# A change to a kernel

A Trainium2 kernel in raw Bass. Each change is traced through the code before it is run; then its result is given, and at the end why.

## The inputs

From the reference program:

~~~python
D_MODEL = 1024
BATCH = 1
SEQ = 256
DEPTH = 2
GRID_W = 64
CTX_LEN = 256
NORM_EPS = 1e-6
ROPE_BASE = 10000.0
Q_BLOCK = 128
MLA_HEADS = 6
MLA_Q_RANK = 256
MLA_KV_RANK = 128
MLA_NOPE = 64
MLA_ROPE = 32
MLA_V = 64
MLA_WIDTH = MLA_HEADS * MLA_V
MLA_SCALE = (MLA_NOPE + MLA_ROPE) ** -0.5
SWA_HEADS = 6
SWA_KV_HEADS = 2
SWA_REP = SWA_HEADS // SWA_KV_HEADS
SWA_HEAD_DIM = 64
SWA_WINDOW = 128
SWA_WIDTH = SWA_HEADS * SWA_HEAD_DIM
SWA_SCALE = SWA_HEAD_DIM ** -0.5
CONV_CH = 256
CONV_K = 3
MIX_WIDTH = MLA_WIDTH + SWA_WIDTH + CONV_CH
IN_SPLITS = (MLA_Q_RANK, MLA_KV_RANK, MLA_ROPE, SWA_WIDTH, SWA_KV_HEADS * SWA_HEAD_DIM, SWA_KV_HEADS * SWA_HEAD_DIM, CONV_CH, CONV_CH, CONV_CH)
IN_WIDTH = sum(IN_SPLITS)
N_EXPERTS = 16
EXPERT_FF = 512
EC_CAPACITY_FACTOR = 2
N_MOD = 6
HEAD_DIM = 64
N_HEADS = 4
MIX_WIDTH_2 = N_HEADS * HEAD_DIM
N_BRANCH = 4
MASK_VALUE = -1e30
SB_QBLOCK = 128
RWKV_DECAY_LORA = 64
RWKV_AAA_LORA = 64
RWKV_MV_LORA = 32
RWKV_GATE_LORA = 128
def setup_inputs(seed=0):
    out = dict(first_inputs(seed))
    for name, value in second_inputs(seed + 1).items():
        if name != "x":
            out[name + "_2"] = value
    return out
def setup_inputs(seed=0):
    import zlib
    import numpy as np
    out = dict(_drawn_inputs(seed))
    spreads = {}
    factors = {'norm1_g': 2.764,
     'mla_q_norm_g': 8.0,
     'mla_kv_norm_g': 8.0,
     'swa_sink': 64.0,
     'norm2_g': 3.036,
     'rwkv_k_k_2': 6.447,
     'rwkv_gn_w_2': 6.118,
     'rwkv_gn_b_2': 6.445,
     'rwkv_v0_2': 5.288,
     'hgrn_gn_g_2': 6.519,
     'norm2_g_2': 2.851,
     'final_g_2': 8.002}
    for name, (base, spread) in spreads.items():
        noise = np.random.default_rng([zlib.crc32(name.encode()), seed]).standard_normal(out[name].shape)
        drawn = base * np.exp(spread * noise) if base else spread * noise
        out[name] = jnp.asarray(drawn.astype(out[name].dtype))
    for name, factor in factors.items():
        out[name] = (out[name] * factor).astype(out[name].dtype)
    return out
~~~

## The kernel

This version passes the check below. Parts that the changes do not touch are left out, as marked.

~~~python
import numpy as np
import concourse.bass as bass
from concourse import mybir
from contextlib import ExitStack
from itertools import chain, islice
F32 = mybir.dt.float32
U32 = mybir.dt.uint32
ALU = mybir.AluOpType
ACT = mybir.ActivationFunctionType
AX = mybir.AxisListType.X
P = 128
D = 1024
KD = D // P
# ... lines 14 to 17 left out
L = 2
H1 = 6
NE, CAP, FF = 16, 32, 512
# ... lines 21 to 26 left out
RING = 3
# ... lines 28 to 123 left out
class Signals:
# ... lines 125 to 127 left out
    def sem(self, kind):
        kind = family(kind)
        if kind not in self.sems:
            self.sems[kind] = self.ctx.enter_context(self.nc.semaphore(f"{self.engine}_{kind}"))
# ... lines 132 to 148 left out
def program(nc, A, out, book):
    ctx = ExitStack()
    with ctx:
# ... lines 152 to 157 left out
        loaded = [sem(f"slot_loaded_{i}") for i in range(RING + 7)]
# ... lines 159 to 162 left out
        ring = sb("ring", RING * SLOT)
# ... lines 164 to 176 left out
        n_first = N_FIRST + L * (2 * 576 + 768 + KD * NE + 12)
# ... lines 178 to 214 left out
        holder = [None] * 8
        def got(*key):
            return (scalar if ("scalar",) + key in book.old else vector).at(*key)
        def take(pe, *key):
            if key[0] == "hgrn_scores":
                b = 6 + key[-1]
            elif key[0] == "mods_rows":
                b = 7
            elif key[0] == "tokens":
                b = 4 + 2 * key[1] + key[2]
            elif key == ("mean", "final2"):
                b = 3
            else:
                b = turn[0] % rotating[0]
                turn[0] += 1
            if holder[b]:
                pe.wait_ge(*got(*holder[b]))
                if holder[b][0] == "expert_down":
                    pe.wait_ge(*vector.at(*holder[b]))
            holder[b] = key
            book.new[("bank",) + key] = b
            return banks[b]
        def keep_busy(pe, n):
            b = take(pe, "idle", turn[0])
            for _ in range(2 * n):
                mm(b[:, 0:2 * P], ones, cst[:, 0:2 * P], 0, 1)
            holder[(turn[0] - 1) % rotating[0]] = None
        def bank(*key):
            return banks[book.old.get(("bank",) + key, 0)]
        def join(me, eng, tag):
            me.close(tag)
            for s in (tensor, scalar, vector):
                value = s.closed(tag)
                if value:
                    eng.wait_ge(*value)
        stream, used, first_block = [], {}, [True]
        CONST_SLOT, STORE_SLOT, SPARE_SLOT, TAIL_SLOT, TOKEN_SLOT, DOWN_SLOT, GATHER_SLOT = range(RING, RING + 7)
        FREED = (SPARE_SLOT, TAIL_SLOT, TOKEN_SLOT)
        FREE_FROM = {(STORE_SLOT, 1): ("heads_done", 0), (STORE_SLOT, 2): ("heads_done", 1), (GATHER_SLOT, 1): ("heads_done", 0),
                     (SPARE_SLOT, 1): ("heads", 1), (TAIL_SLOT, 1): ("heads_done", 1), (TOKEN_SLOT, 1): ("heads_done", 1)}
        holds, holder_before, fills, home = [None] * (RING + 7), [], [], []
        def settle(homes):
            n = len(home)
            best = min(homes, key=lambda a: -1 if holds[a] is None else holds[a])
            home.append(best)
            holder_before.append(holds[best])
            fills.append(sum(a == best for a in home))
            holds[best] = n
        def w_chunk(src, k, n):
            stream.append((src.rearrange("(k p) n -> p k n", p=P), k, n))
            settle([*range(RING)] + [CONST_SLOT] * first_block[0])
        def expert_homes(l, e):
            return [*range(RING), CONST_SLOT, *(() if l < L - 1 else FREED if e else (SPARE_SLOT,))]
        def run_chunk(l, e, src, k, n, homes=None):
            stream.append((src.rearrange("(p k) n -> p k n", p=P), k, n))
            settle(homes or expert_homes(l, e))
        IN1 = [(1312, 1824), (928, 1312), (0, 416), (416, 928)]
        IN2 = [(0, 512), (512, 768), (1792, 2304), (2304, 2560), (768, 1280), (1280, 1792), (2560, 3072), (3072, 3584)]
        ADA_FIRST = 4
        ADA_LATE = 12
        ADA_CUT = (ADA_FIRST, 6)
        ADA_AT = ((12, 14, 16, 18, 20, 22), (1, 3, 5, 7, 9, 11))
        def ada_slot(l, i):
            return ADA_AT[l].index(i) + l * ADA_CUT[1] if i in ADA_AT[l] else None
        def all_heads(l):
            return head_list(l, 0) + (head_list(l, 1) if l < L - 1 else [])
        def ada_after(l, c):
            return range(ADA_FIRST + 2 * c, ADA_FIRST + 2 * c + 2) if l == 0 else ()
        def ada_chunk(l, i):
            w_chunk(A["ada_w"][l, :, i * 512:(i + 1) * 512], KD, 512)
        last_expert, ffn_at, first_block[0] = [], [], True
        for i in range(ADA_FIRST):
            ada_chunk(0, i)
        for l in range(L):
            for c, (a, b) in enumerate(IN1):
                w_chunk(A["w_in"][l, :, a:b], KD, b - a)
                for i in ada_after(l, c):
                    ada_chunk(0, i)
            for i in (range(ADA_CUT[1]), range(ADA_CUT[1], ADA_LATE))[l]:
                ada_chunk(1, i)
# ... lines 295 to 301 stand in the diff
            last_expert.append(len(stream) - 1)
        first_block[0] = False
        for l in range(L):
            for a, b in IN2:
                w_chunk(A["w_in_2"][l, :, a:b], KD, b - a)
            for i in range(2):
                for br in range(4):
                    a = 3584 + br * D + i * 512
                    w_chunk(A["w_in_2"][l, :, a:a + 512], KD, 512)
            for i in range(2):
                w_chunk(A["w_branch_2"][l].rearrange("b k n -> (b k) n")[:, i * 512:(i + 1) * 512], 8, 512)
            for i in range(2):
                w_chunk(A["w_out_2"][l, :, i * 512:(i + 1) * 512], KD, 512)
            ffn_at.append(len(stream))
            for i in range(6):
                n = min(512, DFF - i * 512)
                w_chunk(A["w_ffn_gate_2"][l, :, i * 512:i * 512 + n], KD, n)
                w_chunk(A["w_ffn_up_2"][l, :, i * 512:i * 512 + n], KD, n)
# ... lines 320 to 325 stand in the diff
            return dst.rearrange("p (h b) n -> p h b n", h=src.shape[1]) if len(src.shape) == 4 else dst
        STORE_AT, DOWN_AT = 12288, 21512
        def slot(n):
            src, k, w = stream[n]
            if home[n] == GATHER_SLOT:
                return arena[:, 0:2 * SLOT].rearrange("p (k a n) -> p k a n", k=KD, a=2)[:, :, 1, :]
            base = {CONST_SLOT: cst[:, N_START:N_START + SLOT], STORE_SLOT: arena[:, STORE_AT:STORE_AT + SLOT],
                    SPARE_SLOT: arena[:, AR1:AR1 + SLOT], TAIL_SLOT: arena[:, AR1 + SLOT:AR1 + 2 * SLOT],
                    TOKEN_SLOT: arena[:, SLOT:2 * SLOT], DOWN_SLOT: arena[:, DOWN_AT:DOWN_AT + NF * P]}
            flat_ = base[home[n]] if home[n] in base else ring[:, home[n] * SLOT:(home[n] + 1) * SLOT]
            return flat_[:, 0:k * w].rearrange("p (k n) -> p k n", k=k)
        at = [0]
        def next_weights(pe):
            n = at[0]
            at[0] += 1
            pe.wait_ge(loaded[home[n]], 16 * fills[n])
            return slot(n)
        def chunk_read():
            book.new[("used", at[0] - 1)] = tensor.last
        eps, warmed = stat[:, 100:101], stat[:, 102:103]
        stage = arena[:, 12288:12672].rearrange("p (s c) -> p s c", c=P)
        xtok = arena[:, 8192:8192 + 4096].rearrange("p (s j d) -> p s j d", s=2, j=2)
        sink_row = stat[0:1, 128:152]
        TURNS = ((0, P), (1, rows - P), (2, 16))
        def turn_rows_tensor(pe, s, n):
            b = take(pe, "turned", s)
            PE.transpose(b[:, 0:n], stage[0:n, s, :], ident[0:n, 0:n]).then_inc(*tensor.mark("turned", s))
        def start_tensor(pe):
            pe.wait_ge(const_loaded, 16)
            pe.wait_ge(cond_loaded, 32)
            turn_rows_tensor(pe, *TURNS[2])
            pe.wait_ge(tokens_loaded, 32)
            for s in (1, 0):
                for k in range(KD):
                    b = take(pe, "streams", s, k)
                    for j in range(2):
                        last = PE.transpose(b[:, j * P:(j + 1) * P], xtok[:, s, j, k * P:(k + 1) * P], ident)
                    last.then_inc(*tensor.mark("streams", s, k))
            pe.wait_ge(*scalar.at("cond"))
            rows_tensor(pe, 0, 0)
            pe.wait_ge(vec_loaded, 48)
            turn_rows_tensor(pe, *TURNS[0])
            for i in range(1, ADA_FIRST - 1):
                rows_tensor(pe, 0, i)
            mean_tensor(pe, T2, ("n1", 0))
            rows_tensor(pe, 0, ADA_FIRST - 1)
            ada_tensor(pe, 0, ADA_FIRST - 1)
            pe.wait_ge(rest_loaded, 16 * len(rest_list))
            turn_rows_tensor(pe, *TURNS[1])
            b = take(pe, "sinks")
            mm(b[:, 0:12], ones[0:1, :], sink_row[:, 0:12], 0, 1).then_inc(*tensor.mark("sinks"))
        def start_vector(dve):
            V.memset(eps, EPS).then_inc(*vector.mark("chain"))
            V.memset(no_sums, 0.0).then_inc(*vector.mark("no_sums"))
            V.memset(cond32, 0.0).then_inc(*vector.mark("turned_cond"))
            dve.wait_ge(*tensor.at("turned", 2))
            V.tensor_copy(stat[:, 64:80], bank("turned", 2)[:, 0:16]).then_inc(*vector.mark("turned", 2))
            for k in range(KD):
                dve.wait_ge(*tensor.at("streams", 0, k))
                V.tensor_copy(x[:, k, 0:S], bank("streams", 0, k)[:, 0:S]).then_inc(*vector.mark("streams", 0, k))
            dve.wait_ge(*tensor.at("turned", 0))
            V.tensor_copy(vec[:, 0:P], bank("turned", 0)[:, 0:P]).then_inc(*vector.mark("turned", 0))
            dve.wait_ge(*vector.now("turned"))
            def modulate():
                for i in range(ADA_FIRST):
                    ada_vector(dve, 0, i)
                modulation_vector(dve, 0, "norm1_g", 8)
            unit_vector(dve, T2, ("n1", 0), ahead=modulate)
            dve.wait_ge(*tensor.at("turned", 1))
            V.tensor_copy(vec[:, P:rows], bank("turned", 1)[:, 0:rows - P]).then_inc(*vector.mark("turned", 1))
            V.memset(sinkb, -NEG).then_inc(*vector.mark("chain"))
            dve.wait_ge(*vector.now("chain"))
            dve.wait_ge(*tensor.at("sinks"))
            V.tensor_scalar(sinkb[:, :, 6:12], bank("sinks")[:, 0:12].rearrange("p (l n) -> p l n", l=L), -1.0, None, ALU.mult)\
             .then_inc(*vector.mark("sinks"))
        def start_scalar(act):
            act.wait_ge(*vector.at("turned", 2))
            act.wait_ge(*vector.at("turned_cond"))
            SC.activation(cond32[:, :, COND_AT:COND_AT + 2], stat[:, 64:80].rearrange("p (s k) -> p k s", s=2), ACT.Silu).then_inc(*scalar.mark("cond"))
            for k in range(KD):
# ... lines 406 to 958 left out
        xgs = [arena[:, 0:n * 4096].rearrange("p (k e c) -> p k e c", k=KD, e=NE) for n in (2, 1)]
# ... lines 960 to 963 left out
        sel = [[[a.rearrange("p (e c) -> p e c", e=NE) for a in pair] for pair in both]
# ... lines 965 to 1022 left out
        def between_vector(dve, l, n):
# ... lines 1024 to 1027 left out
            if n == LAST_GATHER:
                dve.wait_ge(*tensor.at("xg", l, NS - 1, KD - 1, 1))
                for s in range(NS):
                    for j in range(2):
                        V.tensor_tensor(sel[l][s][j], sel[l][s][j], aff[:, j, s, :].unsqueeze(2).broadcast_to((P, NE, CAP)), ALU.mult)\
# ... lines 1033 to 1116 left out
        def moe_tensor(pe, l):
# ... lines 1118 to 1120 left out
            def route(s, ks):
                sl = slice(s * S, (s + 1) * S)
                for k in ks:
                    pe.wait_ge(*got("normed", ("n2", l, s), k))
                    last = mm(routed[0:NE, sl], rtr[:, l, k, :], h[:, k, sl], k, KD)
# ... lines 1126 to 1139 left out
            for j in range(2):
                for s in range(NS):
                    o = 32 * j + 16 * s
                    last = PE.transpose(b[:, o:o + 16], logits[:, s * S + j * P:s * S + (j + 1) * P], ident[0:NE, 0:NE])
# ... lines 1144 to 1165 left out
            for e in range(NE):
                expert_tensor(pe, l, e)
            pe.wait_ge(*scalar.at("expert_down", l, NE - 1))
            pe.wait_ge(*vector.at("expert_down", l, NE - 1))
# ... lines 1170 to 1176 left out
        def moe_vector(dve, l):
# ... lines 1178 to 1184 left out
            out_vector(dve, logits[:, 0:NS * S], bank("router", l)[0:NE, 0:NS * S], "router", l)
# ... lines 1186 to 1188 left out
            a, wide_mx = aff[:, :, 0:NS, :], mx.unsqueeze(3).broadcast_to((P, 2, NS, NE))
# ... lines 1190 to 1218 left out
            for e in range(NE):
# ... lines 1220 to 1226 left out
        def moe_scalar(act, l):
# ... lines 1228 to 1242 left out
            for e in range(NE):
# ... lines 1244 to 1842 left out
        def together(*mixers, filler=None, later=None):
            live = list(mixers)
            while live:
                for m in list(live):
# ... lines 1847 to 1850 left out
        def together_scalar(*mixers, filler, later):
            live = list(mixers)
            while live:
                steps, alone = len(live), len(live) == 1
                for m in list(live):
# ... lines 1856 to 2350 left out
        for name, n in VECS:
            r, a = vcol[name], A[name]
# ... lines 2353 to 2359 left out
        rest_list = vec_list[3:] + [(sink_row[:, 0:12], A["swa_sink"].rearrange("a b -> (a b)").rearrange("(o n) -> o n", o=1))]
        late_list = [(cst1, A["consts"][:, N_BOTH:N_BOTH + N_FIRST - N_WINDOW]),
                     (window, A["consts"][:, N_BOTH + N_FIRST - N_WINDOW:N_BOTH + N_FIRST])]
        second_list = []
        for l in range(L):
            late_list += [
                (uq[:, l], A["mla_w_uq"][l].rearrange("(k p) n -> p k n", p=P)),
                (ukv[:, l], A["mla_w_ukv"][l]),
                (rtr[:, l], A["router_w"][l].rearrange("(k p) n -> p k n", p=P)),
            ]
            second_list += [
                (wa2[0:64, l], A["rwkv_w2_2"][l]),
                (wa2[64:128, l], A["rwkv_a2_2"][l]),
                (g2w[:, l], A["rwkv_g2_2"][l]),
            ]
        third_list = [(cst[:, N_START:N_BOTH], A["consts"][:, N_START:N_BOTH])]
        second_list += [(v1w, A["rwkv_v1_2"][0].rearrange("(k p) n -> p k n", p=P)), (v2w[0:32, :], A["rwkv_v2_2"][0])]
        def loads_scalar(act):
            act.dma_start(cst[:, 0:N_START], A["consts"][:, 0:N_START]).then_inc(const_loaded, 16)
            act.dma_start(stage[0:8, 2, :], A["c"].rearrange("a (r c) -> (a r) c", c=P)).then_inc(cond_loaded, 16)
            act.dma_start(stage[8:16, 2, :], A["c_ctx"].rearrange("(r c) -> r c", c=P)).then_inc(cond_loaded, 16)
            for s, name in ((1, "ctx"), (0, "x")):
                act.dma_start(xtok[:, s], A[name][0].rearrange("(j p) d -> p j d", p=P)).then_inc(tokens_loaded, 16)
            for dst, src in vec_list[0:3]:
                act.dma_start(dst, src).then_inc(vec_loaded, 16)
            for dst, src in rest_list:
                act.dma_start(dst, src).then_inc(rest_loaded, 16)
        def late_loads_sync(sp):
            for dst, src in late_list:
                sp.dma_start(dst, src).then_inc(late_loaded, 16)
        def second_loads_sync(sp):
            for dst, src in second_list:
                sp.dma_start(dst, src).then_inc(second_loaded, 16)
        with nc.Block() as block:
            @block.tensor
            def _(pe):
                turn[0], at[0], rotating[0] = 0, 0, 7
                start_tensor(pe)
                tensor.close("start")
                for l in range(L):
                    hybrid_tensor(pe, l)
                    moe_tensor(pe, l)
                join(tensor, pe, "block1")
                for l in range(L):
                    mixer_tensor(pe, l)
                    ffn_tensor(pe, l)
                    join(tensor, pe, ("ffn", l))
            @block.vector
            def _(dve):
                start_vector(dve)
                join(vector, dve, "start")
                for l in range(L):
                    hybrid_vector(dve, l)
                    moe_vector(dve, l)
                join(vector, dve, "block1")
                for l in range(L):
                    mixer_vector(dve, l)
                    ffn_vector(dve, l)
                dve.wait_ge(*scalar.at("mean", "final2"))
                V.reciprocal(token_scale, token_scale).then_inc(*vector.mark("token_scale"))
                dve.wait_ge(*vector.now("token_scale"))
                for j in range(2):
                    dve.wait_ge(*tensor.at("tokens", j, 0))
                    V.tensor_scalar(otok[:, j, 0:512], bank("tokens", j, 0)[:, :], token_scale[:, j:j + 1], None, ALU.mult)\
                     .then_inc(*vector.mark("tokens", j, 0))
            @block.scalar
            def _(act):
                loads_scalar(act)
                act.wait_ge(const_loaded, 16)
                start_scalar(act)
                join(scalar, act, "start")
                for l in range(L):
                    hybrid_scalar(act, l)
                    moe_scalar(act, l)
                join(scalar, act, "block1")
                for l in range(L):
                    mixer_scalar(act, l)
                    ffn_scalar(act, l)
                out_scalar(act, token_scale, bank("mean", "final2")[:, 0:2], "mean", "final2", func=ACT.Sqrt, scale=1.0 / D, bias=eps)
                act.wait_ge(*vector.at("token_scale"))
                for j in range(2):
                    out_scalar(act, otok[:, j, 512:1024], bank("tokens", j, 1)[:, :], "tokens", j, 1, scale=token_scale[:, j:j + 1])
            @block.sync
            def _(sp):
                def load(n):
                    sp.dma_start(load_slot(n), stream[n][0]).then_inc(loaded[home[n]], 16)
# ... lines 2446 to 2452 stand in the diff
                        for s in (tensor, scalar, vector):
                            value = s.closed(FREE_FROM[home[n], fills[n]])
                            if value:
                                sp.wait_ge(*value)
                    if home[n] == DOWN_SLOT:
                        sp.wait_ge(*vector.at("raw", ("m2", int(n > ffn_at[1])), KD - 1))
                    load(n)
                    if n == LATE_AT:
                        late_loads_sync(sp)
                    if n == SECOND_AT:
                        second_loads_sync(sp)
                    if n == last_expert[L - 1] + 2:
                        wait_used(max(m for m in range(n + 1) if home[m] == CONST_SLOT))
                        for dst, src in third_list:
                            sp.dma_start(dst, src).then_inc(second_loaded, 16)
                for j in range(2):
                    sp.wait_ge(*vector.at("tokens", j, 0))
                    sp.wait_ge(*scalar.at("tokens", j, 1))
                    sp.dma_start(out[0, j * P:(j + 1) * P, :], otok[:, j]).then_inc(stored, 16)
                sp.wait_ge(stored, 32)
            @block.gpsimd
            def _(pool):
                sum_pool(pool, T2, ("n1", 0))
                for l in range(L):
                    for s in range(2 if l < L - 1 else 1):
                        sum_pool(pool, S, ("n2", l, s))
                    sum_pool(pool, T2 if l < L - 1 else S, after_moe(l))
                pool.wait_ge(second_loaded, 16 * (len(second_list) + len(third_list)))
                for l in range(L):
                    rwkv_pool(pool, l)
                    sum_pool(pool, S, ("m2", l))
                    if l < L - 1:
                        sum_pool(pool, S, after_ffn(l))
_INS = ["x", "c", "ctx", "c_ctx", "ada_w", "ada_b", "norm1_g", "w_in", "mla_q_norm_g", "mla_w_uq", "mla_kv_norm_g",
        "mla_w_ukv", "swa_sink", "conv_w", "w_o", "norm2_g", "router_w", "exp_w_gate", "exp_w_up", "exp_w_down",
        "final_norm_g", "norm1_g_2", "w_in_2", "rwkv_mu_2", "rwkv_w0_2", "rwkv_w2_2", "rwkv_a0_2", "rwkv_a2_2",
        "rwkv_g2_2", "rwkv_k_k_2", "rwkv_k_a_2", "rwkv_r_k_2", "rwkv_gn_w_2", "rwkv_gn_b_2", "rwkv_v0_2",
        "rwkv_v1_2", "rwkv_v2_2", "hgrn_lb_logits_2", "hgrn_gn_g_2", "w_branch_2", "w_out_2", "norm2_g_2",
        "w_ffn_gate_2", "w_ffn_up_2", "w_ffn_down_2", "final_g_2"]
def kernel(**inputs):
    import concourse.bacc as _bacc
    from concourse.bass_utils import run_bass_kernel_spmd as _run
    arrays = {f"in_{name}": np.ascontiguousarray(inputs[name]) for name in _INS}
    arrays["consts"] = CONST
    book = Book()
    for _ in range(2):
        nc = _bacc.Bacc("TRN2", target_bir_lowering=False, num_devices=1)
        A = {n.removeprefix("in_"): nc.dram_tensor(n, a.shape, mybir.dt.from_np(a.dtype), kind="ExternalInput").ap()
             for n, a in arrays.items()}
        out = nc.dram_tensor("out", (1, S, D), F32, kind="ExternalOutput").ap()
        program(nc, A, out, book)
        book.turn()
    r = _run(nc, [arrays], core_ids=[0])
    return r.results[0]["out"]
~~~

## The check

Each version is built for the chip and then run in the instruction-level simulator with its race detector on. The run must end, and the outputs must be finite and agree with the reference within bounds. A version can fail by a data race, a semaphore race, a deadlock, NaN or inf, wrong values, a read of memory that it has not written, or a refusal by the build. The simulator fills memory that was never written with NaN and refuses most reads of bytes that still belong to an earlier tile. The race detector takes semaphore waits and drains, with what follows from them, as order. Queue order serves between TensorE's matmuls and transposes, except in the row-tile case below; on another engine it does not order a compute instruction's write after an earlier compute instruction's read, whatever the distance. It also counts as data races, when nothing orders them, two engines on one PSUM bank and 32-partition quadrant, reads included; two matmuls from different row tiles of one tiling mode into one bank and quadrant; and two Pool instructions in which different Q7 cores both read or both write the same 16 partitions, the cores being counted from each operand's start partition. A wait on an engine's compute instruction covers its earlier compute instructions. Most reads of SBUF or PSUM bytes last written under another tensor's name are refused, padding included.

## Change 1, to the kernel above

~~~diff
--- before.py
+++ after.py
@@ -295,7 +295,7 @@
             for i in range(2):
                 w_chunk(A["w_o"][l, :, i * 512:(i + 1) * 512], KD, 512)
             for e in range(NE):
-                run_chunk(l, e, A["exp_w_gate"][l, e], KD, FF, [GATHER_SLOT] if l == 0 and e == 1 else None)
+                run_chunk(l, e, A["exp_w_gate"][l, e], KD, FF, None if e != 1 else [GATHER_SLOT] if l == 0 else [*range(RING), CONST_SLOT])
                 run_chunk(l, e, A["exp_w_up"][l, e], KD, FF)
                 stream.append((A["exp_w_down"][l, e].rearrange("(h p b) n -> p h b n", h=2, b=2), FF // P, D))
                 settle(expert_homes(l, e) if e else [STORE_SLOT])
@@ -320,6 +320,9 @@
             for i in range(KD):
                 stream.append((A["w_ffn_down_2"][l, :, i * P:(i + 1) * P].rearrange("(k p) n -> p k n", p=P), NF, P))
                 settle([*range(RING), DOWN_SLOT])
+        load_order = list(range(len(stream)))
+        down0 = last_expert[L - 1] - 3 * NE + 3
+        load_order[down0:down0 + 2] = down0 + 1, down0
         def load_slot(n):
             src, k, w = stream[n]
             dst = slot(n)
@@ -2446,7 +2449,7 @@
                 def wait_used(n):
                     kind, v = book.old.get(("used", n)) or ("mods_rows", 1)
                     sp.wait_ge(tensor.sem(kind), v)
-                for n in range(len(stream)):
+                for n in load_order:
                     if holder_before[n] is not None:
                         wait_used(holder_before[n])
                     if (home[n], fills[n]) in FREE_FROM:
~~~

### Trace

1. Hunk one: for `e == 1` in layer 1, the gate chunk's homes become `[*range(RING), CONST_SLOT]` instead of `expert_homes`; layer 0 keeps `[GATHER_SLOT]`. It touches `home`, `fills`, `holder_before`. Hunk two: `load_order` is an index list with `down0` and `down0 + 1` exchanged. Hunk three: the sync loop runs over `load_order`, which touches the order of waits, of DMAs and of `loaded[...]` increments.

2. Which chunks are exchanged? `last_expert[1]` = X is the down chunk of expert 15. Three chunks per expert put expert 0's gate at X-47, up at X-46, down at X-45. `down0` = X - 48 + 3 = X-45, and X-44 is expert 1's gate. So the gate of expert 1 is issued before the down of expert 0, in layer 1 only. The list remains a permutation.

3. Homes in layer 1. With `first_block` true, ordinary chunks rotate over three ring slots and CONST. Last ones: ada 11, w_o 0, w_o 1. Expert 0's gate finds `holds[SPARE_SLOT]` None, key -1, and takes SPARE fill 1. Its up now sees ring and CONST holders plus a recent SPARE, so it takes the oldest of four, the slot of ada 10. Down goes to STORE fill 2. Expert 1's gate formerly took TAIL; now the oldest of ring and CONST, the slot of ada 11. Up takes TAIL fill 1, down takes TOKEN fill 1, and expert 2's gate takes w_o 0's slot.

4. Can the early gate overwrite a chunk still being read? `holder_before` of X-44 is ada 11's index, X-50, and the loop calls `wait_used` on it before `load(n)`. `chunk_read` records the tensor mark after the reads. The overwrite is ordered.

5. Can the sync queue lock up? The gate's wait needs the tensor engine to reach chunk X-50, and every chunk through X-46 is issued already. The delayed down waits on `("heads_done", 1)`, as it did before. Could that closure need expert 1's gate? `next_weights` consumes in stream order, heads and w_o precede the experts, so no cycle is shown.

6. Could the swap break a slot's fill count? `next_weights` waits `16 * fills[n]` on `loaded[home[n]]`. X-45 increments STORE's semaphore, X-44 a ring or CONST one; they differ. Each home still receives its fills in ascending n. A later fill waits for use of the earlier, which itself followed the tensor's loaded wait, so increments of two fills do not mix. The Trainium skill's DMA page says 16 engine completions may finish independently, and that with two DMAs in flight on one semaphore a wait for the first one's count can pass before it has landed; here the two exchanged loads do not share one.

7. Is any fill-1 of a freed arena region loaded too early? `(TAIL_SLOT, 1)` and `(TOKEN_SLOT, 1)` are in `FREE_FROM` with `("heads_done", 1)`. Their occupants are now up and down of expert 1, still looked up by `(home[n], fills[n])`. Regions are unchanged. TOKEN covers arena 4096..8191, while `xgs[1]` covers 0..4095 as `1 * 4096`, so layer 1's gather does not meet it (SLOT is at least 8*512 by the chunk size, and the TOKEN base was the same before).

8. Does a down chunk fit TOKEN? Size is 4 x 1024 = 4096 elements, equal to a gate's 8 x 512. `load_slot` splits its four rows into h=2, b=2; `slot` derives the read view from the same base. Only GATHER has the interleaved view, and it still holds only layer 0's gate. Good shape and bytes.

9. The later home rotation shifts, so who is CONST's last holder? At `n == last_expert[L - 1] + 2` the loop takes the maximum m with `home[m] == CONST_SLOT`, computed from the new homes. All expert chunks are loaded by then, so `wait_used` can be met, and `third_list` writes after that last read. Block two uses ring slots alone, so nothing refills CONST.

10. `LATE_AT` and `SECOND_AT` are compared with n, and each n occurs once; their lists are issued once even if one equals an exchanged index. The definitions of these constants are left out.

11. Two program passes share `book`; `used` keys are stream indices, not load positions, and the tensor's order is untouched. First-pass fallbacks are replaced in the second.

12. Weighing: the riskiest new access is the early gate DMA into ada 11's slot, closed by `wait_used(holder_before[n])`. The next is expert 1's down in TOKEN, closed by the `heads_done` entry. No fault follows from the printed lines; the forecast is a clean run.

Verdict before the run: it passes the check (chance of passing: 90 in 100).

### Result

The version passed the check. It also gave the right result on a Trainium2 chip.

## Why change 1 passed

A near version deadlocked:

~~~text
DeadlockException: Deadlock detected!
simulate(): machine quiescent with 23 timeline(s) still parked — deadlock:
  core 0 I-11446: parked on SemWait { wait: SyncWait { sync_type: semaphore, id: 130, ant_name: Some("scalar_mean"), wait_mode: sem_ge_imm, wait_value: Some(6), wait_reg: None }, receive_overhead_ns: 7 }
  core 0 I-14277: parked on SemWait { wait: SyncWait { sync_type: semaphore, id: 126, ant_name: Some("tensor_mean"), wait_mode: sem_ge_imm, wait_value: Some(10), wait_reg: None }, receive_overhead_ns: 8 }
[cut]
~~~

From that version to this one:

~~~diff
--- before.py
+++ after.py
@@ -301,7 +301,4 @@
                 settle(expert_homes(l, e) if e else [STORE_SLOT])
             last_expert.append(len(stream) - 1)
-        load_order = list(range(len(stream)))
-        down0 = last_expert[L - 1] - 3 * NE + 3
-        load_order[down0:down0 + 2] = down0 + 1, down0
         first_block[0] = False
         for l in range(L):
@@ -324,4 +321,7 @@
                 stream.append((A["w_ffn_down_2"][l, :, i * P:(i + 1) * P].rearrange("(k p) n -> p k n", p=P), NF, P))
                 settle([*range(RING), DOWN_SLOT])
+        load_order = list(range(len(stream)))
+        down0 = last_expert[L - 1] - 3 * NE + 3
+        load_order[down0:down0 + 2] = down0 + 1, down0
         def load_slot(n):
             src, k, w = stream[n]
~~~

The easiest place to break was where `load_order = list(range(len(stream)))` stands, since it fixes the length of the list at that moment. Here it follows the loop that appends `w_in_2`, `w_branch_2`, `w_out_2`, the ffn chunks and `w_ffn_down_2`. So `for n in load_order` issues every chunk and merely exchanges `down0` and `down0 + 1`.

In the near version the same three lines stood after `last_expert.append(len(stream) - 1)`, before the second block's appends. The list ended at `last_expert[L - 1]`, and the sync engine issued none of the second block's `stream` chunks. `next_weights` then waits on `loaded[home[n]]` for a fill nobody issues. The index `last_expert[L - 1] + 2` is also never reached, so `third_list` is not loaded and the Pool wait on `second_loaded` cannot be met.

The message shows 23 parked timelines and prints waits on `scalar_mean` >= 6 and `tensor_mean` >= 10. These are likely downstream, as the missing loads are not named in the printed part. The deciding rule comes from the code: a wait needs its increment issued.

The exchange itself is sound: the early gate still calls `wait_used(holder_before[n])`, and the two chunks increment different `loaded` semaphores. The pass on the chip was reported separately.

The trace in hindsight. The forecast was right. Steps 3 to 6 carry the exchange: the homes recount correctly, with ada 11 at X-50 and expert 1's gate at X-44. Step 2 calls the list "a permutation" without testing where in the build it is made, the place the near version broke; the placement in the printed diff makes it true.

Step 9 is false in "Block two uses ring slots alone": `w_ffn_down_2` settles in `[*range(RING), DOWN_SLOT]`. Its conclusion that CONST is not refilled holds. Step 10 leaves `LATE_AT` and `SECOND_AT` open, as their definitions are left out; step 5's `heads_done` closure also rests on left-out lines. The result settles both for this version.

To carry over. When a change replaces a loop over `range(len(stream))` by a prebuilt order list, check that the list is built after the last append to the stream, as well as that exchanged entries keep their slot waits and separate semaphores.
